# A change to a kernel

A Trainium2 kernel in raw Bass. Each change is traced through the code before it is run; then its result is given, and at the end why.

## The inputs

From the reference program:

~~~python
D_MODEL = 1024
BATCH = 1
SEQ = 512
DEPTH = 2
GRID_W = 64
CTX_LEN = 256
EPS = 1e-6
F32 = jnp.float32
N_EVEN = (DEPTH + 1) // 2
N_ODD = DEPTH // 2
DA_HEADS = 4
DA_QK_DIM = 64
DA_V_DIM = 2 * DA_QK_DIM
DA_SCALE = DA_QK_DIM ** -0.5
DA_QBLOCK = 128
ROPE_THETA = 10000.0
ROPE_PAIRS = DA_QK_DIM // 4
DA_QW = DA_HEADS * 2 * DA_QK_DIM
DA_VW = DA_HEADS * DA_V_DIM
DA_IN = 2 * DA_QW + DA_VW
GDN_HEADS = 4
GDN_DK = 128
GDN_DV = 128
GDN_CONV = 4
GDN_CHUNK = 64
GDN_W = GDN_HEADS * GDN_DK
GDN_VW = GDN_HEADS * GDN_DV
GDN_IN = 2 * GDN_W + 2 * GDN_VW + 4 * GDN_HEADS
L0_IN = DA_IN + GDN_IN
MIX0_OUT = DA_VW + GDN_VW
LRU_WIDTH = D_MODEL
LRU_BLOCKS = 8
LRU_BW = LRU_WIDTH // LRU_BLOCKS
LRU_CONV = 4
LRU_C = 8.0
FFN_HIDDEN = int(math.ceil(8 * D_MODEL / 3 / 256)) * 256
kernel_name = "hybrid_diffattn_gdn_rglru_prefix_dit"
~~~

The reference program's inputs, by name, type and shape:

~~~text
x: float32 [1, 512, 1024]
c: float32 [1, 1024]
ctx: float32 [1, 256, 1024]
c_ctx: float32 [1024]
ev_norm1: float32 [1, 1024]
ev_norm2: float32 [1, 1024]
ev_ada_w: float32 [1, 1024, 6144]
ev_ada_b: float32 [1, 6144]
ev_w_in: float32 [1, 1024, 3600]
ev_w_out: float32 [1, 1024, 1024]
ev_q_norm: float32 [1, 64]
ev_k_norm: float32 [1, 64]
ev_lam_q1: float32 [1, 64]
ev_lam_k1: float32 [1, 64]
ev_lam_q2: float32 [1, 64]
ev_lam_k2: float32 [1, 64]
ev_sub_norm: float32 [1, 128]
ev_gdn_conv: float32 [1, 4, 1536]
ev_gdn_a_log: float32 [1, 2, 4]
ev_gdn_dt_bias: float32 [1, 2, 4]
ev_gdn_o_norm: float32 [1, 128]
ev_ffn_w_gu: float32 [1, 1024, 5632]
ev_ffn_w_down: float32 [1, 2816, 1024]
od_norm1: float32 [1, 1024]
od_norm2: float32 [1, 1024]
od_ada_w: float32 [1, 1024, 6144]
od_ada_b: float32 [1, 6144]
od_w_in: float32 [1, 1024, 2048]
od_conv_w: float32 [1, 4, 1024]
od_conv_b: float32 [1, 1024]
od_w_r: float32 [1, 2, 8, 128, 128]
od_b_r: float32 [1, 2, 1024]
od_w_i: float32 [1, 2, 8, 128, 128]
od_b_i: float32 [1, 2, 1024]
od_lam: float32 [1, 2, 1024]
od_w_out: float32 [1, 1024, 1024]
od_ffn_w_gu: float32 [1, 1024, 5632]
od_ffn_w_down: float32 [1, 2816, 1024]
~~~

## The kernel

This version passes the check below. Parts that the changes do not touch are left out, as marked.

~~~python
import concourse.bass as bass
from concourse import mybir
import numpy as np
P = 128
D = 1024
KD = D // P
CT, LT = 256, 512
T = CT + LT
TC = T // 2
NTT = T // P
NCT = CT // P
CP, LP, TP = 2, 2 + CT + 2, 774
PADDED = TP - 4
F = 2816
KH = F // 2 // P
H = 4
EPS = 1e-6
LAMBDA_INIT = 0.2
GRID_W = 64
NU0 = 28
SCOLS = 16
def shape_constants():
# ... lines 23 to 44 left out
class Gemm:
    def __init__(self, name, n, k, kind, segs, after, flush=False):
        self.name, self.n, self.k, self.kind, self.segs, self.flush = name, n, k, kind, segs, flush
        self.act_out = {"both": n, "dve": 0, "act": n, "turns": n // 2}[kind]
        self.dve_out = {"both": n, "dve": n, "act": 0, "turns": n // 2}[kind]
        self.pend = None if after is None or after.flush else after.last_group
        self.last_group = segs[-1][2]
        self.ub = after.ub + after.n if after else 0
        self.ea = after.ea + after.act_out if after else 6
        self.ed = after.ed + after.dve_out if after else 6
def build(nc, A, out, stop=99, dump=None):
    f32, f32r = mybir.dt.float32, mybir.dt.float32r
    ALU, ACT, AX = mybir.AluOpType, mybir.ActivationFunctionType, mybir.AxisListType
    ds = bass.ds
    BASE = (nc.sbuf_base + 31) // 32 * 32
    place = [BASE]
    def at(off, name, shape, dt=f32):
        return nc.alloc_sbuf_tensor_at(name, [P] + list(shape), dt, offset=off)
    def region(nbytes):
        off = place[0]
        place[0] += (nbytes + 31) // 32 * 32
        return off
    R_X = region(4 * KD * T)
    R_Y = region(8 * KD * T)
    R_U = region(4 * NU0 * TP)
    R_W = region(4 * 2 * KH * P)
    R_S = region(8 * 2 * KH * P)
    R_A = region(4 * 2 * KD * P)
    X = at(R_X, "X", [KD, T])
    YH = at(R_Y, "YH", [KD, T], f32r)
    YL = at(R_Y + 4 * KD * T, "YL", [KD, T], f32r)
    U = at(R_U, "U", [NU0, TP])
    WRAW = at(R_W, "WRAW", [2, KH * P])
    WHI = at(R_S, "WHI", [2, KH * P], f32r)
    WLO = at(R_S + 4 * 2 * KH * P, "WLO", [2, KH * P], f32r)
    ARAW = at(R_A, "ARAW", [2, D])
    def small(name, shape, dt=f32):
        n = 4
        for s in shape:
            n *= s
        return at(region(n), name, shape, dt)
    CST = small("CST", [3, P])
    IDENT, ONES, HEADS = CST[:, 0, :], CST[:, 1, :], CST[:, 2, :]
    VT = small("VT", [3, P])
    SC = small("SC", [2 * KD])
    MOD = [small(f"MOD{l}", [48, 2]) for l in range(2)]
    AN = small("AN", [2, KD, 2])
    R_C = region(8 * D)
    ACC = at(R_C, "ACC", [2, D])
    EPSC = small("EPSC", [1])
    RS = at(R_U + 79872, "RS", [T])
    SQA = at(R_U + 82944, "SQA", [T])
    WSR = at(R_U + 82944, "WSR", [KD, SCOLS])
    WSH = at(R_U + 83456, "WSH", [KD, SCOLS], f32r)
    WSL = at(R_U + 83968, "WSL", [KD, SCOLS], f32r)
    SG = small("SG", [NTT, SCOLS])
    assert place[0] <= 229368, place[0]
    XTOK = at(R_U, "XTOK", [NTT, D])
    VR = at(R_U + 4 * NTT * D, "VR", [3, P])
    CR = at(R_U + 4 * NTT * D + 4 * 3 * P, "CR", [P])
    AFIRST = [at(R_Y, "AFIRST0", [6, 2 * D]), at(R_U + 28672, "AFIRST1", [2, 2 * D])]
    SQ = at(R_U + 67584, "SQ", [2, T])
    TMP = at(R_U + 67584 + 8 * T, "TMP", [2, T])
    VK = at(R_Y, "VK", [NTT, H * P])
    PR = at(R_Y + 12288, "PR", [2, 2, T])
    WT = at(R_Y + 24576, "WT", [2, T])
    ROPE = at(R_Y + 30720, "ROPE", [2, LT])
    HSQ = at(R_Y + 34816, "HSQ", [2, PADDED])
    HRS = at(R_Y + 40992, "HRS", [2, PADDED])
    GN = at(R_C, "GN", [16])
    AST = at(R_C + 64, "AST", [24, 8])
    LAM = at(R_C + 832, "LAM", [8])
    OA = at(R_U + 4 * 8 * TP, "OA", [H, T])
    CV = at(R_Y, "CV", [2, PADDED])
    KTOK = at(R_U, "KTOK", [NTT, H, P])
    VTOK = at(R_U + 12288, "VTOK", [NTT, H, P])
    OG = at(R_U + 4 * 20 * TP, "OG", [H, T])
# ... lines 122 to 125 left out
    TRI = at(R_Y + 40960, "TRI", [16, P])
    small_at = [R_C + 1024]
    def gdn_small(name):
        small_at[0] += 192
        return at(small_at[0] - 192, name, [6, 8])
    BETA, GX, GE, GZ, GZ2, GP, GG, GC, GL, EG, EGL, DEC, BEG = [gdn_small(n) for n in (
        "BETA", "GX", "GE", "GZ", "GZ2", "GP", "GG", "GC", "GL", "EG", "EGL", "DEC", "BEG")]
    ALDT = at(R_C + 1024 + 13 * 192, "ALDT", [2, 8])
    EAL = at(R_C + 1024 + 13 * 192 + 64, "EAL", [8])
    OSQ = at(R_U, "OSQ", [2, T])
    ORS = at(R_U + 8 * T, "ORS", [2, T])
    OT = at(R_U + 16 * T, "OT", [2, T])
    OGAIN = at(R_C + 4096, "OGAIN", [2])
    HH = at(R_U, "HH", [KH, T], f32r)
    HL = at(R_U + 4 * KH * T, "HL", [KH, T], f32r)
    SILU = at(R_U + 67584, "SILU", [T])
    HF = at(R_U + 67584 + 4 * T, "HF", [T])
    UG = at(R_U, "UG", [KD, LT])
    XR = at(R_U + 16384, "XR", [KD, TP])
    XC = at(R_U + 41152, "XC", [KD, TP])
    WG = at(R_U + 65920, "WG", [2, 2, KD, P])
    LB = [[at(off + 6176 * b, f"L{n}{b}", [2, PADDED]) for b, n in enumerate("RIA")]
          for off in (R_Y, R_Y + 18528, R_U + 16384)]
    LH = [at(R_Y + 37056, "LH0", [2, PADDED]), at(R_U + 16384 + 18528, "LH1", [2, PADDED])]
    LS = [at(R_C + 64 * b, f"LS{b}", [16]) for b in range(7)]
    OUTT = at(R_U, "OUTT", [LT // P, D])
    G = [nc.alloc_psum_tensor(f"G{s}", [P, 2, 512], f32) for s in range(2)]
    N = nc.alloc_psum_tensor("N", [P, 2, 512], f32)
    MA = nc.alloc_psum_tensor("MA", [P, 2, 512], f32)
    M, ADA = MA[:, 0, :], MA[:, 1, :]
    BANKS = [G[0][:, 0, :], G[0][:, 1, :], G[1][:, 0, :], G[1][:, 1, :]]
    WIN0 = Gemm("win0", NU0, KD, "both", [(0, 4, 2), (4, 8, 3), (8, 12, 4), (12, 14, None)], None)
# ... lines 158 to 169 left out
    GEMMS = [WIN0, WOUT0, GU0A, DN0A, GU0B, DN0B, WIN1X, WIN1G, WOUT1, GU1A, DN1A, GU1B, DN1B]
    sem = nc.alloc_semaphore
    cst_in, vec_in, x_in, ws_in = sem("cst_in"), sem("vec_in"), sem("x_in"), sem("ws_in")
    vr_zero, small_set = sem("vr_zero"), sem("small_set")
    vec_t, vt_set, sc_set = sem("vec_t"), sem("vt_set"), sem("sc_set")
    x_t = sem("x_t")
    raw_full = [sem("raw_full0"), sem("raw_full1")]
    hi_split, lo_split, mm_done = sem("hi_split"), sem("lo_split"), sem("mm_done")
    evac_act, evac_dve = sem("evac_act"), sem("evac_dve")
    ada_full = [sem("ada_full0"), sem("ada_full1")]
    ada_first = [sem(f"ada_first{b}") for b in range(4)]
    c_in, c_t, sqa_set = sem("c_in"), sem("c_t"), sem("sqa_set")
    ada_used, ada_red, mod_set, gain_set = sem("ada_used"), sem("ada_red"), sem("mod_set"), sem("gain_set")
    sq_done, sq_mm, rs_done, tmp_done, yh_done, yl_done = (
        sem("sq_done"), sem("sq_mm"), sem("rs_done"), sem("tmp_done"), sem("yh_done"), sem("yl_done"))
    ws_split, sg_mm, sg_set = sem("ws_split"), sem("sg_mm"), sem("sg_set")
    dump_in = sem("dump_in")
    rope_in, mask_in, ald_in = sem("rope_in"), sem("mask_in"), sem("ald_in")
    gn_set, lam_prod, lam_mm, lam_exp, lam_set = sem("gn_set"), sem("lam_prod"), sem("lam_mm"), sem("lam_exp"), sem("lam_set")
    hsq_done, hsq_mm, hln_done, hrs_done, hn_done = sem("hsq_done"), sem("hsq_mm"), sem("hln_done"), sem("hrs_done"), sem("hn_done")
    rope_sw, rope_cos, rope_done = sem("rope_sw"), sem("rope_cos"), sem("rope_done")
# ... lines 191 to 235 left out
    NVEC = len(rows) + len(halves)
    V0, V1, V2 = VT[:, 0, :], VT[:, 1, :], VT[:, 2, :]
    def wtile(w, k0, kn, col, n=P):
        return w[k0 * P:(k0 + kn) * P, :].rearrange("(k p) c -> p k c", p=P)[:, :, ds(col, n)]
    def sp_unit(sp, g, i, s, src):
        if not (isinstance(i, int) and g.ub + 2 * i + s < 2):
            sp.wait_ge(lo_split, g.ub + 2 * i + s - 1)
        sp.dma_start(WRAW[:, s, 0:g.k * P].rearrange("p (k c) -> p k c", c=P), src).then_inc(raw_full[s], 16)
    def act_hi(act, g, i, s):
        act.wait_ge(raw_full[s], 16 * (g.ub // 2 + i + 1))
        if not (isinstance(i, int) and g.ub + 2 * i + s < 2):
            act.wait_ge(mm_done, g.ub + 2 * i + s - 1)
        nc.scalar.activation(WHI[:, s, 0:g.k * P], WRAW[:, s, 0:g.k * P], ACT.Copy).then_inc(hi_split, 1)
    def act_stream(act, g, out, started=False, then=None):
        if not started:
            for s in range(2):
# ... lines 252 to 257 left out
        for s in range(2):
            if then:
                act_hi(act, then, 0, s)
            if out:
                out(g.n // 2 - 1, s)
    def sp_stream(sp, g, src, started=False):
        for i0, i1, gi in g.segs:
            def pair(i):
                for s in range(2):
                    if not (started and isinstance(i, int) and i == 0):
                        sp_unit(sp, g, i, s, src(i, s))
                    if gi is not None:
                        sp_ada(sp, gi, i - i0, s)
            first = i0
            if i0 == 0 or gi == 2:
                pair(i0)
                first = i0 + 1
            with sp.Fori(first, i1) as i:
                pair(i)
    def pe_stream(pe, g, chunks, hi, lo, ready):
        def product(i, s):
            return pe_products(s, g.k, chunks, hi, lo, ready if isinstance(i, int) and i == 0 and s == 0 else None)
        pe.wait_ge(evac_act, g.ea)
        pe.wait_ge(evac_dve, g.ed)
        def unit(i, s):
            pe.wait_ge(lo_split, g.ub + 2 * i + s + 1)
            if not (isinstance(i, int) and i == 0):
                if g.kind in ("both", "act"):
                    pe.wait_ge(evac_act, g.ea + 2 * i + s - 1)
                if g.kind in ("both", "dve"):
                    pe.wait_ge(evac_dve, g.ed + 2 * i + s - 1)
                if g.kind == "turns":
                    pe.wait_ge(evac_dve if s else evac_act, (g.ed if s else g.ea) + i)
            product(i, s).then_inc(mm_done, 1)
        pend = g.pend
        for i0, i1, gi in g.segs:
            unit(i0, 0)
            if pend is not None:
                pe_ada_sum(pe, pend)
            unit(i0, 1)
            with pe.Fori(i0 + 1, i1) as i:
                for s in range(2):
                    unit(i, s)
            pend = gi
        if g.flush and pend is not None:
            pe_ada_sum(pe, pend)
    def dve_stream(dve, g, out):
        pend = g.pend
        for i0, i1, gi in g.segs:
            for s in range(2):
                out(i0, s)
                if gi is not None:
                    dve_ada(dve, gi, 0, s)
                if pend is not None:
                    dve_mod(dve, pend)
                    pend = None
            with dve.Fori(i0 + 1, i1) as i:
                for s in range(2):
                    out(i, s)
                    if gi is not None:
                        dve_ada(dve, gi, i - i0, s)
            pend = gi
        if g.flush and pend is not None:
            dve_mod(dve, pend)
    def pool_lo(pool, g, norm=None):
        def low(i, s):
            pool.wait_ge(hi_split, g.ub + 2 * i + s + 1)
            nc.gpsimd.tensor_tensor(WLO[:, s, 0:g.k * P], WRAW[:, s, 0:g.k * P],
                                    WHI[:, s, 0:g.k * P].bitcast(f32), ALU.subtract).then_inc(lo_split, 1)
        def add(i, s):
            t0 = segs(norm)[0][0]
            u = 2 * i + s
            pool.wait_ge(sq_done, KD * norm + u + 1)
            pool.wait_ge(sqa_set, (KD + 1) * (norm - 1) + u + 1)
            nc.gpsimd.tensor_tensor(SQA[:, t0:T], SQA[:, t0:T], SQ[:, s, t0:T], ALU.add).then_inc(sqa_set, 1)
        if norm is None:
            with pool.Fori(0, g.n // 2) as i:
# ... lines 335 to 343 left out
        if norm == 3:
            pool.wait_ge(ug_set, KD)
        nc.gpsimd.memset(SQA[:], 0.0).then_inc(sqa_set, 1)
        with pool.Fori(1, g.n // 2) as i:
            for s in range(2):
# ... lines 349 to 352 left out
    def act_squares(act, g, norm):
        t0 = segs(norm)[0][0]
        def out(i, s):
            u = 2 * i + s
            act.wait_ge(evac_dve, g.ed + u + 1)
            act.wait_ge(sqa_set, (KD + 1) * (norm - 1) + u)
            nc.scalar.activation(SQ[:, s:s + 1, t0:T], X[:, ds(u, 1), t0:T], ACT.Square).then_inc(sq_done, 1)
        return out
    def pe_products(s, kn, chunks, hi, lo, ready=None):
        for k in range(kn):
            if ready:
                ready(k)
            wh, wl = WHI[:, s, k * P:(k + 1) * P], WLO[:, s, k * P:(k + 1) * P]
            for c, (t0, n) in enumerate(chunks):
                o = G[s][:, c, 0:n]
                nc.tensor.matmul(o, wl, hi[:, k, t0:t0 + n], start=k == 0, stop=False)
                nc.tensor.matmul(o, wh, lo[:, k, t0:t0 + n], start=False, stop=False)
                last = nc.tensor.matmul(o, wh, hi[:, k, t0:t0 + n], start=False, stop=k == kn - 1)
        return last
    PADS = [(0, CP), (CP + CT, LP), (LP + LT, TP)]
    pads_set = sem("pads_set")
    BOTH = [(0, TC), (TC, TC)]
    def slab(gi, k):
        w = A["ev_ada_w" if gi < 6 else "od_ada_w"][0]
        return w.rearrange("(k p) c -> p k c", p=P)[:, ds(k, 1), D * (gi % 6):D * (gi % 6 + 1)]
    def first_slab(k):
        return AFIRST[0][:, k, :] if k < 6 else AFIRST[1][:, k - 6, :]
    def sp_ada(sp, gi, j, s):
        r = 8 * (gi - 2) + 2 * j + s
        if not (isinstance(j, int) and r < 2):
            sp.wait_ge(ada_used, r - 1)
        sp.dma_start(ARAW[:, s:s + 1, :], slab(gi, 2 * j + s)).then_inc(ada_full[s], 16)
    def dve_ada(dve, gi, j, s):
        dve.wait_ge(ada_full[s], 16 * (4 * (gi - 2) + j + 1))
        if isinstance(j, int) and j == 0 and s == 0:
            dve.wait_ge(ada_red, gi)
        else:
            dve.wait_ge(ada_used, 8 * (gi - 2) + 2 * j + s)
        for c in range(2):
            if isinstance(j, int) and j == 0 and s == 0:
                last = nc.vector.tensor_scalar(ACC[:, c, :], ARAW[:, s, :], SC[:, c:c + 1], None, ALU.mult)
            else:
                last = nc.vector.scalar_tensor_tensor(ACC[:, c:c + 1, :], ARAW[:, s:s + 1, :], SC[:, ds(2 * (2 * j + s) + c, 1)],
                                                      ACC[:, c:c + 1, :], ALU.mult, ALU.add)
        last.then_inc(ada_used, 1)
    def pe_ada_sum(pe, gi):
        pe.wait_ge(ada_used, 8 * (gi - 1))
        for f in range(KD):
            for c in range(2):
                o = ADA[:, 16 * gi + 2 * f + c:16 * gi + 2 * f + c + 1]
                last = nc.tensor.matmul(o, ACC[:, c, f * P:(f + 1) * P], ONES[:, 0:1], start=True, stop=True)
        last.then_inc(ada_red, 1)
    def dve_mod(dve, gi):
        dve.wait_ge(ada_red, max(gi + 1, 2))
        l, v = gi // 6, gi % 6
        return nc.vector.tensor_tensor(
            MOD[l][:, 8 * v:8 * v + 8, :], ADA[:, 16 * gi:16 * gi + 16].rearrange("p (u c) -> p u c", c=2),
            V0[:, 32 + 48 * l + 8 * v:40 + 48 * l + 8 * v].unsqueeze(2).broadcast_to([P, KD, 2]), ALU.add).then_inc(mod_set, 1)
    def segs(n):
        return [(CT, T, 0)] if n == 3 else [(0, CT, 1), (CT, T, 0)]
    def nchunks(n):
        return [(CT, LT)] if n == 3 else BOTH
    def act_norm(act, n, between=None):
        t0 = segs(n)[0][0]
        chunks = nchunks(n)
# ... lines 418 to 424 left out
        for c, (a, m) in enumerate(chunks):
            nc.scalar.activation(RS[:, a:a + m], N[:, c, 0:m], ACT.Ln, bias=EPSC[:, 0:1], scale=1.0 / D).then_inc(rs_done, 1)
        act.wait_ge(rs_done, 3 * n + len(chunks))
        nc.scalar.activation(RS[:, t0:T], RS[:, t0:T], ACT.Exp, scale=-0.5).then_inc(rs_done, 1)
        if between:
            between()
# ... lines 431 to 436 left out
    def pe_norm_first(pe, k):
        pe.wait_ge(sq_done, k + 1)
        for c, (a, m) in enumerate(BOTH):
            last = nc.tensor.matmul(N[:, c, 0:m], ONES, SQ[:, k % 2, a:a + m], start=k == 0, stop=k == KD - 1)
        last.then_inc(sq_mm, 1)
    def pe_norm(pe, n):
        pe.wait_ge(sqa_set, (KD + 1) * n)
        for c, (a, m) in enumerate(nchunks(n)):
            last = nc.tensor.matmul(N[:, c, 0:m], ONES, SQA[:, a:a + m], start=True, stop=True)
        last.then_inc(sq_mm, 1)
    def ready_norm(pe, n):
        return lambda k: pe.wait_ge(yl_done, KD * n + k + 1)
    def dve_norm(dve, n):
        dve.wait_ge(rs_done, 3 * n + len(nchunks(n)) + 1)
        def scaled(k):
            if k >= 2:
                dve.wait_ge(yl_done, KD * n + k - 1)
            for a, b, cond in segs(n):
                last = nc.vector.scalar_tensor_tensor(TMP[:, k % 2, a:b], X[:, k, a:b], AN[:, n % 2, k, cond:cond + 1],
                                                      RS[:, a:b], ALU.mult, ALU.mult)
            last.then_inc(tmp_done, 1)
        scaled(0)
        for k in range(KD):
            if k + 1 < KD:
                scaled(k + 1)
            dve.wait_ge(yh_done, KD * n + k + 1)
            dve.wait_ge(tmp_done, KD * n + k + 1)
            for a, b, cond in segs(n):
                last = nc.vector.scalar_tensor_tensor(
                    YL[:, k, a:b], TMP[:, k % 2, a:b], MOD[n // 2][:, 24 * (n % 2) + k, cond:cond + 1],
                    YH[:, k, a:b].bitcast(f32), ALU.add, ALU.subtract)
            last.then_inc(yl_done, 1)
    def dve_gain(n):
        l = n // 2
        return nc.vector.scalar_tensor_tensor(
            AN[:, n % 2, :, :], MOD[l][:, 24 * (n % 2) + 8:24 * (n % 2) + 16, :], 1.0,
            V0[:, 8 * n:8 * n + 8].unsqueeze(2).broadcast_to([P, KD, 2]), ALU.add, ALU.mult)
    FLAT = [G[s][:].rearrange("p a b -> p (a b)") for s in range(2)]
    HC = PADDED // 2
    def act_headnorm(act, group, first, width, busy):
        nc.scalar.preload_act_table_set("natural_log_exp_and_others")
        def pair(i):
            for s in range(2):
                if not isinstance(i, int):
                    busy(i, s)
                nc.scalar.activation(HSQ[:, s:s + 1, :], U[:, ds(first + 2 * i + s, 1), CP:CP + PADDED],
                                     ACT.Square).then_inc(hsq_done, 1)
            for s in range(2):
                act.wait_ge(hsq_mm, 8 * group + 2 * i + s + 1)
                nc.scalar.activation(HRS[:, s, :].rearrange("p (a b) -> p a b", a=2), G[s][:, :, 0:HC], ACT.Ln,
                                     bias=EPSC[:, 0:1], scale=1.0 / width).then_inc(hln_done, 1)
                act.wait_ge(hln_done, 8 * group + 2 * i + s + 1)
                nc.scalar.activation(HRS[:, s, :], HRS[:, s, :], ACT.Exp, scale=-0.5).then_inc(hrs_done, 1)
        pair(0)
        with act.Fori(1, 4) as i:
            pair(i)
    def pe_headnorm(pe, group, matrix):
        with pe.Fori(0, 4) as i:
            for s in range(2):
                pe.wait_ge(hsq_done, 8 * group + 2 * i + s + 1)
                for c in range(2):
                    last = nc.tensor.matmul(G[s][:, c, 0:HC], matrix, HSQ[:, s, c * HC:(c + 1) * HC], start=True, stop=True)
                last.then_inc(hsq_mm, 1)
    def dve_headnorm(dve, group, first, i, s):
        dve.wait_ge(hrs_done, 8 * group + 2 * i + s + 1)
        u = U[:, ds(first + 2 * i + s, 1), CP:CP + PADDED]
        nc.vector.scalar_tensor_tensor(u, u, GN[:, ds(8 * group + 2 * i + s, 1)], HRS[:, s:s + 1, :],
                                       ALU.mult, ALU.mult).then_inc(hn_done, 1)
    ITEMS = [(qt, h) for qt in range(NTT) for h in range(H)]
    def qcol(qt):
        return CP + qt * P if qt < NCT else LP + (qt - NCT) * P
    def keys(qt):
        return (256, 512, NCT) if qt < NCT else (256, 1024, NTT)
    def pe_scores(pe, j):
        qt, h = ITEMS[j]
        for m in range(2):
            if j:
                pe.wait_ge(ex_done, 2 * (j - 1) + m + 1)
            r = slice(64 * m, 64 * m + 64)
            q = U[r, h, qcol(qt):qcol(qt) + P]
            last = nc.tensor.matmul(FLAT[m][:, 256:512], q, U[r, H + h, CP:CP + CT], start=True, stop=True)
            if qt >= NCT:
                last = nc.tensor.matmul(FLAT[m][:, 512:1024], q, U[r, H + h, LP:LP + LT], start=True, stop=True)
            last.then_inc(sc_mm, 1)
    def dve_softmax_max(dve, j):
        a, b, _ = keys(ITEMS[j][0])
        for m in range(2):
            dve.wait_ge(sc_mm, 2 * j + m + 1)
            nc.vector.reduce_max(AST[:, j, m:m + 1], FLAT[m][:, a:b], AX.X).then_inc(max_set, 1)
        for m in range(2):
            dve.wait_ge(max_set, 2 * j + m + 1)
            nc.vector.tensor_scalar(AST[:, j, 2 + m:3 + m], AST[:, j, m:m + 1], -0.125, None, ALU.mult).then_inc(nb_set, 1)
    def act_exp(act, j):
        a, b, _ = keys(ITEMS[j][0])
        for m in range(2):
            act.wait_ge(nb_set, 2 * j + m + 1)
            if j >= 2:
                act.wait_ge(wt_mm, j - 1)
            nc.scalar.activation(PR[:, j % 2, m, 0:b - a], FLAT[m][:, a:b], ACT.Exp, bias=AST[:, j, 2 + m:3 + m],
                                 scale=0.125, accum_out=AST[:, j, 4 + m:5 + m]).then_inc(ex_done, 1)
    def dve_combine(dve, j):
        a, b, _ = keys(ITEMS[j][0])
        n = b - a
        p0, p1 = PR[:, j % 2, 0, 0:n], PR[:, j % 2, 1, 0:n]
        dve.wait_ge(ex_done, 2 * j + 2)
        nc.vector.reciprocal(AST[:, j, 6:8], AST[:, j, 4:6]).then_inc(rec_set, 1)
        dve.wait_ge(rec_set, 3 * j + 1)
        nc.vector.tensor_scalar(AST[:, j, 7:8], AST[:, j, 7:8], LAM[:, 4:5], None, ALU.mult).then_inc(rec_set, 1)
        nc.vector.tensor_scalar(p0, p0, AST[:, j, 6:7], None, ALU.mult).then_inc(rec_set, 1)
        dve.wait_ge(rec_set, 3 * j + 3)
        nc.vector.scalar_tensor_tensor(p0, p1, AST[:, j, 7:8], p0, ALU.mult, ALU.add).then_inc(w_set, 1)
    NFLAT = N[:].rearrange("p a b -> p (a b)")
    OBANK = [M, ADA]
    def pe_weights_t(pe, j):
        _, _, kt = keys(ITEMS[j][0])
        pe.wait_ge(w_set, j + 1)
        if j:
            pe.wait_ge(wt_set, j)
        for t in range(kt):
            last = nc.tensor.transpose(NFLAT[:, t * P:(t + 1) * P], PR[:, j % 2, 0, t * P:(t + 1) * P], IDENT)
        last.then_inc(wt_mm, 1)
    def act_weights_t(act, j):
        _, _, kt = keys(ITEMS[j][0])
        act.wait_ge(wt_mm, j + 1)
        if j >= 2:
            act.wait_ge(pv_mm, j - 1)
        nc.scalar.activation(WT[:, j % 2, 0:kt * P], NFLAT[:, 0:kt * P], ACT.Copy).then_inc(wt_set, 1)
    def pe_values(pe, j):
        _, h = ITEMS[j]
        _, _, kt = keys(ITEMS[j][0])
        pe.wait_ge(wt_set, j + 1)
        if j >= 2:
            pe.wait_ge(oa_set, j - 1)
        for t in range(kt):
            last = nc.tensor.matmul(OBANK[j % 2][:, 0:P], VK[:, t, h * P:(h + 1) * P], WT[:, j % 2, t * P:(t + 1) * P],
                                    start=t == 0, stop=t == kt - 1)
        last.then_inc(pv_mm, 1)
    def act_output(act, j):
        qt, h = ITEMS[j]
        act.wait_ge(pv_mm, j + 1)
        nc.scalar.activation(OA[:, h, qt * P:(qt + 1) * P], OBANK[j % 2][:, 0:P], ACT.Copy).then_inc(oa_set, 1)
    def dve_softplus(dve, x, e, z, z2, p, done, count):
        def step(ins):
            nonlocal count
            count += 1
            ins.then_inc(done, 1)
            dve.wait_ge(done, count)
# ... lines 584 to 593 left out
    ORDER = [[0, 1, 2, 3, 4, 5], [1, 0, 5, 4, 3, 2]]
    GBANK = [[G[0][:, 0, :], G[0][:, 1, :], G[1][:, 0, :]], [G[1][:, 1, :], N[:, 0, :], N[:, 1, :]]]
    LEVELS = 7
    def heads(ap):
        return ap.rearrange("p (h c) -> p h c", c=P)
    def per_head(table, d, j):
        return table[:, j, 4 * d:4 * d + 4].unsqueeze(2).broadcast_to([P, H, P])
    def all_heads(mask):
        return mask.unsqueeze(1).broadcast_to([P, H, P])
# ... lines 603 to 621 left out
    def pe_finish(pe):
        for o in range(8):
            pe.wait_ge(osq_done, o + 1)
            if o >= 2:
                pe.wait_ge(oln_done, o - 1)
            for c in range(2):
                last = nc.tensor.matmul(G[o % 2][:, c, 0:TC], ONES, OSQ[:, o % 2, c * TC:(c + 1) * TC], start=True, stop=True)
            last.then_inc(osq_mm, 1)
# ... lines 630 to 652 left out
    MODF = [MOD[l][:].rearrange("p a b -> p (a b)") for l in range(2)]
    def dve_residual(dve, g, l, v):
        parts = ([(0, 0, CT, 0, 1), (0, CT, TC, CT, 0), (1, 0, TC, TC, 0)] if l == 0 else [(0, 0, LT, CT, 0)])
        def out(i, s):
            dve.wait_ge(mm_done, g.ub + 2 * i + s + 1)
            for c, a, b, t0, cond in parts:
                x = X[:, ds(2 * i + s, 1), t0:t0 + b - a]
                last = nc.vector.scalar_tensor_tensor(x, G[s][:, c:c + 1, a:b], MODF[l][:, ds(2 * (8 * v + 2 * i + s) + cond, 1)],
                                                      x, ALU.mult, ALU.add)
            last.then_inc(evac_dve, 1)
        dve_stream(dve, g, out)
    def ffn_tokens(l):
        return (2, 0, TC, slice(0, T)) if l == 0 else (1, 0, LT, slice(CT, T))
    def result(s, l):
        c, a, b, _ = ffn_tokens(l)
        return G[s][:, 0:c, a:b]
    def chunked(ap, l):
        return ap.rearrange("p (a b) -> p a b", a=ffn_tokens(l)[0])
    def act_gate_up(act, g, l, hb, then):
        tok = ffn_tokens(l)[3]
        def out(i, s):
            if s == 0:
                act.wait_ge(mm_done, g.ub + 2 * i + 1)
                if not (isinstance(i, int) and i == 0):
                    act.wait_ge(evac_dve, g.ed + i)
                nc.scalar.activation(chunked(SILU[:, tok], l), result(0, l), ACT.Silu).then_inc(evac_act, 1)
            else:
                act.wait_ge(evac_dve, g.ed + i + 1)
                nc.scalar.activation(HH[:, ds(i, 1), tok], HF[:, tok].unsqueeze(1), ACT.Copy).then_inc(hh_set, 1)
        act_stream(act, g, out, started=True, then=then)
    def dve_gate_up(dve, g, l, hb):
        tok = ffn_tokens(l)[3]
        def out(i, s):
            if s == 0:
                return
            dve.wait_ge(mm_done, g.ub + 2 * i + 2)
            dve.wait_ge(evac_act, g.ea + i + 1)
            if not (isinstance(i, int) and i == 0 and hb == 0):
                dve.wait_ge(hl_set, KH * hb + i)
            nc.vector.tensor_tensor(chunked(HF[:, tok], l), chunked(SILU[:, tok], l), result(1, l), ALU.mult).then_inc(evac_dve, 1)
            dve.wait_ge(hh_set, KH * hb + i + 1)
            dve.wait_ge(evac_dve, g.ed + i + 1)
            nc.vector.tensor_tensor(HL[:, ds(i, 1), tok], HF[:, tok].unsqueeze(1), HH[:, ds(i, 1), tok].bitcast(f32),
                                    ALU.subtract).then_inc(hl_set, 1)
        dve_stream(dve, g, out)
    def gate_up_src(l, half):
        w = A["ev_ffn_w_gu" if l == 0 else "od_ffn_w_gu"][0]
        return lambda i, s: wtile(w, 0, KD, F * s + KH * P * half + i * P)
    def down_src(l, half):
        w = A["ev_ffn_w_down" if l == 0 else "od_ffn_w_down"][0]
        return lambda i, s: wtile(w, KH * half, KH, (2 * i + s) * P)
    LAT = [(CT, LT)]
    FFNS = [(GU0A, DN0A, 0), (GU0B, DN0B, 0), (GU1A, DN1A, 1), (GU1B, DN1B, 1)]
    def act_ffn(act, hb):
        gu, dn, l = FFNS[hb]
        act_gate_up(act, gu, l, hb, dn)
        at_dn = GEMMS.index(dn)
        act_stream(act, dn, act_squares(act, dn, 2) if hb == 1 else None, started=True,
                   then=GEMMS[at_dn + 1] if at_dn + 1 < len(GEMMS) else None)
    def pe_ffn(pe, hb):
        gu, dn, l = FFNS[hb]
        chunks = BOTH if l == 0 else LAT
        pe_stream(pe, gu, chunks, YH, YL, ready_norm(pe, 1 + 2 * l) if hb % 2 == 0 else None)
        pe_stream(pe, dn, chunks, HH, HL, lambda k: pe.wait_ge(hl_set, KH * hb + k + 1))
    def dve_ffn(dve, hb):
        gu, dn, l = FFNS[hb]
        dve_gate_up(dve, gu, l, hb)
        dve_residual(dve, dn, l, 5)
    GB = [G[0], G[1], N, MA]
# ... lines 722 to 740 left out
        sp_stream(sp, WIN0, win0_src, started=True)
# ... lines 742 to 799 left out
    def _(pool):
        nc.gpsimd.memset(VR[:], 0.0).then_inc(vr_zero, 1)
        nc.gpsimd.memset(EPSC[:], EPS).then_inc(small_set, 1)
        pool.wait_ge(ws_split, 1)
        nc.gpsimd.tensor_tensor(WSL[:], WSR[:], WSH[:].bitcast(f32), ALU.subtract).then_inc(ws_split, 1)
        pool_lo(pool, WIN0)
        if stop == 1:
# ... lines 807 to 820 left out
        for n in range(6):
            for d in range(2):
                q, j = 2 * n + d, ORDER[d][n]
                if n:
                    pool.wait_ge(su_mm, q - 1)
                nc.gpsimd.tensor_tensor(gb["AB", d][:], all_heads(IDENT), per_head(GC, d, j), ALU.mult).then_inc(dg_set, 1)
            for d in range(2):
                q, j = 2 * n + d, ORDER[d][n]
# ... lines 829 to 881 left out
    def _(act):
        act.dma_start(XTOK[:, 0:NCT, :], A["ctx"][0].rearrange("(t p) d -> p t d", p=P)).then_inc(x_in, 16)
        act.dma_start(XTOK[:, NCT:NTT, :], A["x"][0].rearrange("(t p) d -> p t d", p=P)).then_inc(x_in, 16)
        act.wait_ge(c_t, 1)
        nc.scalar.activation(SC[:].rearrange("p (k c) -> p c k", c=2), M[:, 0:16].rearrange("p (c k) -> p c k", c=2),
                             ACT.Silu).then_inc(sc_set, 1)
        for q in range(0, 2 * NTT, 2):
            act.wait_ge(x_t, q + 1)
# ... lines 890 to 894 left out
        def first_splits():
            act.wait_ge(ws_in, 16)
            nc.scalar.activation(WSH[:], WSR[:], ACT.Copy).then_inc(ws_split, 1)
            for s in range(2):
                act_hi(act, WIN0, 0, s)
        act_norm(act, 0, first_splits)
        g = WIN0
        def out(i, s):
            act.wait_ge(mm_done, g.ub + 2 * i + s + 1)
            nc.scalar.activation(U[:, ds(2 * i + s, 1), LP + P:LP + LT], G[s][:, 1:2, 0:TC], ACT.Copy).then_inc(evac_act, 1)
        act_stream(act, g, out, started=True)
        if stop == 1:
            return
        act.wait_ge(evac_dve, g.ed + g.dve_out)
        act_headnorm(act, 0, 0, 64, lambda i, s: act.wait_ge(rope_done, 2 * i + s - 1))
        act.wait_ge(lam_mm, 1)
        nc.scalar.activation(LAM[:, 2:4], M[:, 0:2], ACT.Exp).then_inc(lam_exp, 1)
        for t in range(NTT):
            act.wait_ge(vk_t, t + 1)
            nc.scalar.activation(VK[:, t, :], N[:, t % 2, :], ACT.Copy).then_inc(vk_set, 1)
        for j in range(len(ITEMS) + 2):
            if j < len(ITEMS):
                act_exp(act, j)
            if 1 <= j <= len(ITEMS):
# ... lines 919 to 927 left out
        nc.scalar.activation(U[:, 24:28, CP:CP + PADDED], U[:, 24:28, CP:CP + PADDED], ACT.Silu)
        nc.scalar.activation(BETA[:], SG[:, :, 0:8], ACT.Sigmoid).then_inc(gate_act, 1)
        act.wait_ge(silu_done, 12)
        act_headnorm(act, 1, 12, 1, lambda i, s: act.wait_ge(hn_done, 7 + 2 * i + s))
# ... lines 932 to 991 left out
        def out(i, s):
            act.wait_ge(mm_done, WIN1X.ub + 2 * i + s + 1)
            nc.scalar.activation(XR[:, ds(2 * i + s, 1), LP + P:LP + LT], G[s][:, 1:2, 0:TC], ACT.Copy).then_inc(evac_act, 1)
        act_stream(act, WIN1X, out, started=True, then=WIN1G)
        def out(i, s):
            act.wait_ge(mm_done, WIN1G.ub + 2 * i + s + 1)
            nc.scalar.activation(UG[:, ds(2 * i + s, 1), :], G[s][:, 0:1, :], ACT.Gelu_apprx_tanh).then_inc(evac_act, 1)
# ... lines 999 to 1031 left out
        for k in range(KD):
            act.wait_ge(ug_set, k + 1)
            nc.scalar.activation(YH[:, k, CT:T], UG[:, k, :], ACT.Copy).then_inc(gyh_done, 1)
        act_stream(act, WOUT1, act_squares(act, WOUT1, 3), started=True, then=GU1A)
        act.wait_ge(evac_dve, WOUT1.ed + WOUT1.dve_out)
# ... lines 1037 to 1043 left out
    def _(pe):
        pe.wait_ge(cst_in, 16)
        pe.wait_ge(c_in, 32)
        nc.tensor.transpose(M[:, 0:16], CR[0:16, :], IDENT[0:16, 0:16]).then_inc(c_t, 1)
        pe.wait_ge(x_in, 32)
        for q in range(2 * NTT):
# ... lines 1050 to 1054 left out
            last.then_inc(x_t, 1)
        pe.wait_ge(vec_in, 16 * NVEC)
        pe.wait_ge(sc_set, 1)
        for t in range(3):
            last = nc.tensor.transpose(M[:, t * P:(t + 1) * P], VR[:, t, :], IDENT)
        last.then_inc(vec_t, 1)
        for k in range(KD):
            if k % 2 == 0:
                pe.wait_ge(ada_first[k // 2], 32)
            for f in range(2 * KD):
                last = nc.tensor.matmul(ADA[:, 2 * f:2 * f + 2], first_slab(k)[:, f * P:(f + 1) * P],
                                        SC[:, 2 * k:2 * k + 2], start=k == 0 and f == 0, stop=k == KD - 1,
                                        skip_group_check=True)
            if k == KD - 1:
                last.then_inc(ada_red, 2)
            pe_norm_first(pe, k)
        def first_ready(k):
            pe.wait_ge(yl_done, k + 1)
            if k == 0:
                pe.wait_ge(ws_split, 2)
                pe.wait_ge(vt_set, 1)
            for t in range(NTT):
                yh, yl = YH[:, k, t * P:(t + 1) * P], YL[:, k, t * P:(t + 1) * P]
                o = M[:, t * SCOLS:(t + 1) * SCOLS]
                nc.tensor.matmul(o, yl, WSH[:, k, :], start=k == 0 and t == 0, stop=False, skip_group_check=True)
                nc.tensor.matmul(o, yh, WSL[:, k, :], start=False, stop=False, skip_group_check=True)
                last = nc.tensor.matmul(o, yh, WSH[:, k, :], start=False, stop=k == KD - 1, skip_group_check=True)
            if k == KD - 1:
                last.then_inc(sg_mm, 1)
        pe_stream(pe, WIN0, BOTH, YH, YL, first_ready)
        if stop == 1:
            return
        pe.wait_ge(evac_act, WIN0.ea + WIN0.act_out)
        pe.wait_ge(evac_dve, WIN0.ed + WIN0.dve_out)
        pe_headnorm(pe, 0, HEADS)
        pe.wait_ge(lam_prod, 1)
        nc.tensor.matmul(M[:, 0:2], ONES[0:64, :], LAM[0:64, 0:2], start=True, stop=True).then_inc(lam_mm, 1)
        for t in range(NTT):
            if t >= 2:
# ... lines 1094 to 1097 left out
        pe.wait_ge(rope_done, 8)
        pe.wait_ge(vk_set, NTT)
        for j in range(len(ITEMS) + 2):
            if j < len(ITEMS):
# ... lines 1102 to 1112 left out
        for d in range(2):
            nc.tensor.matmul(M[:, 24 * d:24 * d + 24], TRI[:, d, :], GG[:, :, 4 * d:4 * d + 4], start=True, stop=True)
        nc.tensor.matmul(M[:, 48:96], ONES, GG[:], start=True, stop=True).then_inc(gate_mm, 1)
        pe.wait_ge(hn_done, 16)
        for t in range(NTT):
            for v in range(2):
# ... lines 1119 to 1122 left out
                last.then_inc(kv_t, 1)
        pe.wait_ge(kv_act, NTT)
        pe.wait_ge(kv_dve, NTT)
        def four(bank, lhs, rhs, sem_, **kw):
            for h in range(H):
                last = nc.tensor.matmul(bank[:, h * P:(h + 1) * P], lhs(h), rhs(h), start=True, stop=True)
            last.then_inc(sem_, 1)
        for n in range(6):
            for d in range(2):
# ... lines 1132 to 1134 left out
                if n:
                    pe.wait_ge(og_set, q - 1)
                    pe.wait_ge(s_set, q - 1)
                    pe.wait_ge(vn_set, q - 1)
                nc.tensor.matmul(GBANK[d][0], ONES, gb["AB", d][:].rearrange("p h c -> p (h c)"), start=True, stop=True).then_inc(row_mm, 1)
                four(GBANK[d][1], lambda h: U[:, 16 + h, c0:c0 + P], lambda h: U[:, 16 + h, c0:c0 + P], g_mm)
                four(GBANK[d][2], lambda h: U[:, 16 + h, c0:c0 + P], lambda h: U[:, 12 + h, c0:c0 + P], kq_mm)
# ... lines 1142 to 1196 left out
                    nc.tensor.matmul(o, gb["S", d][:, h, :], gb["QG", d][:, h, :], start=True, stop=False)
# ... lines 1198 to 1203 left out
        pe_finish(pe)
        pe_stream(pe, WOUT0, BOTH, YH, YL, lambda k: pe.wait_ge(oyl_done, k + 1))
        pe_norm(pe, 1)
        pe_ffn(pe, 0)
# ... lines 1208 to 1225 left out
        pe.wait_ge(sig_done, 4 * KD)
        pe_stream(pe, WOUT1, LAT, YH, YL, lambda k: pe.wait_ge(gyl_done, k + 1))
        pe_norm(pe, 3)
        pe_ffn(pe, 2)
# ... lines 1230 to 1237 left out
            last.then_inc(out_t, 1)
    @block.vector
    def _(dve):
        for q in range(1, 2 * NTT, 2):
            dve.wait_ge(x_t, q + 1)
            nc.vector.tensor_copy(X[:, 4:8, q // 2 * P:(q // 2 + 1) * P],
                                  BANKS[q % 4].rearrange("p (k c) -> p k c", c=P)).then_inc(evac_dve, 1)
        dve.wait_ge(vec_t, 1)
        nc.vector.tensor_copy(VT[:], M[:, 0:3 * P].rearrange("p (t c) -> p t c", c=P)).then_inc(vt_set, 1)
        dve.wait_ge(vt_set, 1)
        dve_mod(dve, 0)
        dve_mod(dve, 1)
        dve.wait_ge(mod_set, 2)
        dve_gain(0).then_inc(gain_set, 1)
        dve.wait_ge(gain_set, 1)
        dve_norm(dve, 0)
        dve.wait_ge(sg_mm, 1)
        nc.vector.tensor_copy(SG[:], M[:, 0:NTT * SCOLS].rearrange("p (t c) -> p t c", c=SCOLS)).then_inc(sg_set, 1)
        g = WIN0
        for a, b in PADS:
            nc.vector.memset(U[:, :, a:b], 0.0).then_inc(pads_set, 1)
        def out(i, s):
            dve.wait_ge(mm_done, g.ub + 2 * i + s + 1)
            nc.vector.tensor_copy(U[:, ds(2 * i + s, 1), CP:CP + CT], G[s][:, 0:1, 0:CT])
            nc.vector.tensor_copy(U[:, ds(2 * i + s, 1), LP:LP + P], G[s][:, 0:1, CT:TC]).then_inc(evac_dve, 1)
        dve_stream(dve, g, out)
        if stop == 1:
            return
        nc.vector.tensor_copy(GN[:, 0:4], V2[:, 48:49].broadcast_to([P, 4]))
        nc.vector.tensor_copy(GN[:, 4:8], V2[:, 49:50].broadcast_to([P, 4]))
        nc.vector.memset(GN[:, 8:12], float(P) ** -0.5)
        nc.vector.memset(GN[:, 12:16], 1.0).then_inc(gn_set, 1)
        nc.vector.tensor_tensor(LAM[:, 0:1], V2[:, 50:51], V2[:, 51:52], ALU.mult)
        nc.vector.tensor_tensor(LAM[:, 1:2], V2[:, 52:53], V2[:, 53:54], ALU.mult).then_inc(lam_prod, 1)
        dve.wait_ge(gn_set, 1)
        dve.wait_ge(rope_in, 16)
        swap = [(p + 16) % 32 for p in range(32)]
        for i in range(4):
            for s in range(2):
# ... lines 1277 to 1285 left out
                dve.wait_ge(rope_cos, 2 * i + s + 1)
                nc.vector.tensor_tensor(lat, sw, HRS[:, s:s + 1, 0:LT], ALU.add).then_inc(rope_done, 1)
        dve.wait_ge(lam_exp, 1)
        nc.vector.tensor_tensor(LAM[:, 4:5], LAM[:, 3:4], LAM[:, 2:3], ALU.subtract).then_inc(lam_set, 1)
        dve.wait_ge(lam_set, 1)
        nc.vector.tensor_scalar(LAM[:, 4:5], LAM[:, 4:5], -LAMBDA_INIT, None, ALU.add).then_inc(lam_set, 1)
        dve.wait_ge(lam_set, 2)
        for j in range(len(ITEMS) + 1):
# ... lines 1294 to 1297 left out
        if stop == 2:
            return
        dve.wait_ge(pads_set, 3)
        dve.wait_ge(oa_set, len(ITEMS))
        def conv(i):
            for s in range(2):
                cv = CV[:, s:s + 1, :]
                def tap(k):
                    return U[:, ds(12 + 2 * i + s, 1), k:k + PADDED], V2[:, ds(12 * k + 2 * i + s, 1)]
# ... lines 1307 to 1310 left out
                for a, k in enumerate((0, 1, 3)):
                    x, w = tap(k)
                    dve.wait_ge(cv_tap, 3 * (2 * i + s) + a + 1)
                    nc.vector.scalar_tensor_tensor(cv, x, w, cv, ALU.mult, ALU.add).then_inc(cv_tap if k < 3 else cv_done, 1)
        conv(0)
        with dve.Fori(1, 6) as i:
            conv(i)
        dve.wait_ge(ald_in, 32)
        nc.vector.tensor_tensor(GX[:], SG[:, :, 8:16], ALDT[:, 1, :].unsqueeze(1).broadcast_to([P, 6, 8]), ALU.add).then_inc(gate_dve, 1)
        with dve.Fori(0, 4) as i:
            for s in range(2):
# ... lines 1322 to 1337 left out
        for n in range(6):
            for d in range(2):
                q, j = 2 * n + d, ORDER[d][n]
                E, ET = gb["E", d][:], gb["ET", d][:]
# ... lines 1342 to 1350 left out
            for d in range(2):
                q, j = 2 * n + d, ORDER[d][n]
                E, ET = gb["E", d][:], gb["ET", d][:]
# ... lines 1354 to 1360 left out
            for d in range(2):
                dve.wait_ge(ab_set, 14 * n + d + 1)
                if n:
                    dve.wait_ge(su_mm, 2 * n + d - 1)
                nc.vector.tensor_tensor(gb["TB", d][:], all_heads(IDENT), gb["AB", d][:], ALU.subtract).then_inc(t_first, 1)
            for lv in range(1, LEVELS):
                for d in range(2):
                    dve.wait_ge(rp_mm, 12 * n + 2 * (lv - 1) + d + 1)
                    R = gb["RB", d][:]
                    nc.vector.tensor_tensor(R, R, heads(GBANK[d][2]), ALU.subtract).then_inc(r_upd, 1)
            for d in range(2):
                q, j = 2 * n + d, ORDER[d][n]
                S = gb["S", d][:]
                dve.wait_ge(o_mm, q + 1)
                og = OG[:, :, j * P:(j + 1) * P]
                if q:
                    dve.wait_ge(og_set, q)
                nc.vector.tensor_tensor(og, og, heads(GBANK[d][0]), ALU.add).then_inc(og_set, 1)
                nc.vector.tensor_tensor(S, S, per_head(EGL, d, j), ALU.mult).then_inc(sd_set, 1)
                dve.wait_ge(sd_set, q + 1)
                dve.wait_ge(su_mm, q + 1)
                nc.vector.tensor_tensor(S, S, heads(GBANK[d][1]), ALU.add).then_inc(s_set, 1)
        if stop == 3:
            return
# ... lines 1385 to 1406 left out
        def out(i, s):
            dve.wait_ge(mm_done, WIN1X.ub + 2 * i + s + 1)
            nc.vector.tensor_copy(XR[:, ds(2 * i + s, 1), CP:CP + CT], G[s][:, 0:1, 0:CT])
            nc.vector.tensor_copy(XR[:, ds(2 * i + s, 1), LP:LP + P], G[s][:, 0:1, CT:TC]).then_inc(evac_dve, 1)
        dve_stream(dve, WIN1X, out)
        dve.wait_ge(evac_dve, WIN1X.ed + WIN1X.dve_out)
        dve.wait_ge(evac_act, WIN1X.ea + WIN1X.act_out)
        dve.wait_ge(lpads_set, 3)
        with dve.Fori(0, KD) as k:
            xc = XC[:, ds(k, 1), CP:CP + PADDED]
            w = [V1[:, ds(74 + 8 * j + k, 1)] for j in range(4)]
            x = [XR[:, ds(k, 1), j:j + PADDED] for j in range(4)]
            nc.vector.tensor_scalar(xc, x[2], w[2], V1[:, ds(16 + k, 1)], ALU.mult, ALU.add).then_inc(lconv_tap, 1)
            for a, j in enumerate((0, 1, 3)):
                dve.wait_ge(lconv_tap, 3 * k + a + 1)
# ... lines 1422 to 1426 left out
        CTX, LATS = slice(0, CT), slice(LP - CP, LP - CP + LT)
# ... lines 1428 to 1465 left out
_INS = ["x", "c", "ctx", "c_ctx", "ev_norm1", "ev_norm2", "ev_ada_w", "ev_ada_b", "ev_w_in", "ev_w_out",
# ... lines 1467 to 1470 left out
def kernel(**inputs):
# ... lines 1472 to 1479 left out
    for name, a in given:
        arrays[f"in_{name}_dram"] = a
        aps[name] = nc.dram_tensor(f"in_{name}_dram", a.shape, _mybir.dt.from_np(a.dtype), kind="ExternalInput").ap()
    out = nc.dram_tensor("out_0_dram", (1, LT, D), _mybir.dt.float32, kind="ExternalOutput").ap()
# ... lines 1484 to 1487 left out
~~~

## The check

Each version is built for the chip and then run in the instruction-level simulator with its race detector on. The run must end, and the outputs must be finite and agree with the reference within bounds. A version can fail by a data race, a semaphore race, a deadlock, NaN or inf, wrong values, a read of memory that it has not written, or a refusal by the build. The simulator fills memory that was never written with NaN and refuses most reads of bytes that still belong to an earlier tile.

## Change 1, to the kernel above

~~~diff
--- before.py
+++ after.py
@@ -97,6 +97,7 @@
     WSR = at(R_U + 82944, "WSR", [KD, SCOLS])
     WSH = at(R_U + 83456, "WSH", [KD, SCOLS], f32r)
     WSL = at(R_U + 83968, "WSL", [KD, SCOLS], f32r)
+    SGF = at(R_U + 67584 + 8 * T, "SGF", [T])
     SG = small("SG", [NTT, SCOLS])
     assert place[0] <= 229368, place[0]
     XTOK = at(R_U, "XTOK", [NTT, D])
@@ -178,7 +179,8 @@
     evac_act, evac_dve = sem("evac_act"), sem("evac_dve")
     ada_full = [sem("ada_full0"), sem("ada_full1")]
     ada_first = [sem(f"ada_first{b}") for b in range(4)]
-    c_in, c_t, sqa_set = sem("c_in"), sem("c_t"), sem("sqa_set")
+    c_in, c_t, sqa_set, sg_t = sem("c_in"), sem("c_t"), sem("sqa_set"), sem("sg_t")
+    acc_set = sem("acc_set")
     ada_used, ada_red, mod_set, gain_set = sem("ada_used"), sem("ada_red"), sem("mod_set"), sem("gain_set")
     sq_done, sq_mm, rs_done, tmp_done, yh_done, yl_done = (
         sem("sq_done"), sem("sq_mm"), sem("rs_done"), sem("tmp_done"), sem("yh_done"), sem("yl_done"))
@@ -274,7 +276,7 @@
                 first = i0 + 1
             with sp.Fori(first, i1) as i:
                 pair(i)
-    def pe_stream(pe, g, chunks, hi, lo, ready):
+    def pe_stream(pe, g, chunks, hi, lo, ready, after_first=None):
         def product(i, s):
             return pe_products(s, g.k, chunks, hi, lo, ready if isinstance(i, int) and i == 0 and s == 0 else None)
         pe.wait_ge(evac_act, g.ea)
@@ -295,6 +297,8 @@
             if pend is not None:
                 pe_ada_sum(pe, pend)
             unit(i0, 1)
+            if after_first and i0 == 0:
+                after_first()
             with pe.Fori(i0 + 1, i1) as i:
                 for s in range(2):
                     unit(i, s)
@@ -396,7 +400,10 @@
                                                       ACC[:, c:c + 1, :], ALU.mult, ALU.add)
         last.then_inc(ada_used, 1)
     def pe_ada_sum(pe, gi):
-        pe.wait_ge(ada_used, 8 * (gi - 1))
+        if gi:
+            pe.wait_ge(ada_used, 8 * (gi - 1))
+        else:
+            pe.wait_ge(acc_set, KD)
         for f in range(KD):
             for c in range(2):
                 o = ADA[:, 16 * gi + 2 * f + c:16 * gi + 2 * f + c + 1]
@@ -1061,27 +1068,33 @@
         for k in range(KD):
             if k % 2 == 0:
                 pe.wait_ge(ada_first[k // 2], 32)
-            for f in range(2 * KD):
-                last = nc.tensor.matmul(ADA[:, 2 * f:2 * f + 2], first_slab(k)[:, f * P:(f + 1) * P],
+            for f in range(KD):
+                last = nc.tensor.matmul(ADA[:, 16 + 2 * f:18 + 2 * f], first_slab(k)[:, D + f * P:D + (f + 1) * P],
                                         SC[:, 2 * k:2 * k + 2], start=k == 0 and f == 0, stop=k == KD - 1,
                                         skip_group_check=True)
             if k == KD - 1:
-                last.then_inc(ada_red, 2)
+                last.then_inc(ada_red, 1)
             pe_norm_first(pe, k)
+        pe_ada_sum(pe, 0)
         def first_ready(k):
             pe.wait_ge(yl_done, k + 1)
             if k == 0:
                 pe.wait_ge(ws_split, 2)
-                pe.wait_ge(vt_set, 1)
-            for t in range(NTT):
-                yh, yl = YH[:, k, t * P:(t + 1) * P], YL[:, k, t * P:(t + 1) * P]
-                o = M[:, t * SCOLS:(t + 1) * SCOLS]
-                nc.tensor.matmul(o, yl, WSH[:, k, :], start=k == 0 and t == 0, stop=False, skip_group_check=True)
-                nc.tensor.matmul(o, yh, WSL[:, k, :], start=False, stop=False, skip_group_check=True)
-                last = nc.tensor.matmul(o, yh, WSH[:, k, :], start=False, stop=k == KD - 1, skip_group_check=True)
+                pe.wait_ge(rs_done, 3)
+            for c, (a, n) in enumerate(BOTH):
+                o = N[0:SCOLS, c, 0:n]
+                nc.tensor.matmul(o, WSL[:, k, :], YH[:, k, a:a + n], start=k == 0, stop=False)
+                nc.tensor.matmul(o, WSH[:, k, :], YL[:, k, a:a + n], start=False, stop=False)
+                last = nc.tensor.matmul(o, WSH[:, k, :], YH[:, k, a:a + n], start=False, stop=k == KD - 1)
             if k == KD - 1:
                 last.then_inc(sg_mm, 1)
-        pe_stream(pe, WIN0, BOTH, YH, YL, first_ready)
+        def after_first():
+            pe.wait_ge(sg_t, 1)
+            for t in range(NTT):
+                last = nc.tensor.transpose(M[:, t * SCOLS:(t + 1) * SCOLS], SGF[0:SCOLS, t * P:(t + 1) * P],
+                                           IDENT[0:SCOLS, 0:SCOLS])
+            last.then_inc(sg_mm, 1)
+        pe_stream(pe, WIN0, BOTH, YH, YL, first_ready, after_first)
         if stop == 1:
             return
         pe.wait_ge(evac_act, WIN0.ea + WIN0.act_out)
@@ -1244,6 +1257,20 @@
                                   BANKS[q % 4].rearrange("p (k c) -> p k c", c=P)).then_inc(evac_dve, 1)
         dve.wait_ge(vec_t, 1)
         nc.vector.tensor_copy(VT[:], M[:, 0:3 * P].rearrange("p (t c) -> p t c", c=P)).then_inc(vt_set, 1)
+        for k in range(KD):
+            if k % 2 == 0:
+                dve.wait_ge(ada_first[k // 2], 32)
+            if k == 0:
+                dve.wait_ge(sc_set, 1)
+            else:
+                dve.wait_ge(acc_set, k)
+            for c in range(2):
+                if k == 0:
+                    last = nc.vector.tensor_scalar(ACC[:, c, :], first_slab(k)[:, 0:D], SC[:, c:c + 1], None, ALU.mult)
+                else:
+                    last = nc.vector.scalar_tensor_tensor(ACC[:, c, :], first_slab(k)[:, 0:D], SC[:, 2 * k + c:2 * k + c + 1],
+                                                          ACC[:, c, :], ALU.mult, ALU.add)
+            last.then_inc(acc_set, 1)
         dve.wait_ge(vt_set, 1)
         dve_mod(dve, 0)
         dve_mod(dve, 1)
@@ -1252,7 +1279,7 @@
         dve.wait_ge(gain_set, 1)
         dve_norm(dve, 0)
         dve.wait_ge(sg_mm, 1)
-        nc.vector.tensor_copy(SG[:], M[:, 0:NTT * SCOLS].rearrange("p (t c) -> p t c", c=SCOLS)).then_inc(sg_set, 1)
+        nc.vector.tensor_copy(SGF[0:SCOLS].rearrange("p (a b) -> p a b", a=2), N[0:SCOLS, :, 0:TC]).then_inc(sg_t, 1)
         g = WIN0
         for a, b in PADS:
             nc.vector.memset(U[:, :, a:b], 0.0).then_inc(pads_set, 1)
@@ -1261,6 +1288,8 @@
             nc.vector.tensor_copy(U[:, ds(2 * i + s, 1), CP:CP + CT], G[s][:, 0:1, 0:CT])
             nc.vector.tensor_copy(U[:, ds(2 * i + s, 1), LP:LP + P], G[s][:, 0:1, CT:TC]).then_inc(evac_dve, 1)
         dve_stream(dve, g, out)
+        dve.wait_ge(sg_mm, 2)
+        nc.vector.tensor_copy(SG[:], M[:, 0:NTT * SCOLS].rearrange("p (t c) -> p t c", c=SCOLS)).then_inc(sg_set, 1)
         if stop == 1:
             return
         nc.vector.tensor_copy(GN[:, 0:4], V2[:, 48:49].broadcast_to([P, 4]))
~~~

### Trace

1. The diff, hunk by hunk.
- `SGF = at(R_U + 67584 + 8 * T, ...)`: a new [T] fp32 alias inside R_U, no new region.
- `sg_t`, `acc_set`: two new semaphores.
- `pe_stream`: `after_first` hook, called after `unit(i0, 1)` of the first segment.
- `pe_ada_sum`: for `gi == 0` waits `acc_set >= KD`.
- PE prologue: slab matmuls only for ADA columns 16 to 31, `ada_red` +1; then `pe_ada_sum(pe, 0)` for columns 0 to 15, `ada_red` +1. `first_ready` writes `N[0:16]` instead of M; `vt_set` wait replaced by `rs_done >= 3`. `after_first` transposes SGF into M and increments `sg_mm`.
- DVE: accumulates slab halves into ACC; copies N to SGF with `sg_t`; the SG copy moves after `dve_stream` behind `sg_mm >= 2`.

2. Place of SGF. T = 768, so the offset is 67584 + 6144 = 73728 and the size 3072: bytes 73728 to 76800 of R_U. TMP sits at the same 73728, length 6144. Also U starts at R_U with 28 rows of 774 * 4 = 3096 bytes, 86688 in all. U row 23 spans 71208 to 74304 and row 24 spans 74304 to 77400. So SGF lies over TMP, the end of U row 23 and most of U row 24.

3. Question: is TMP still in use when SGF is written? The copy follows `dve.wait_ge(sg_mm, 1)`. That increment is on the last k = 7 matmul of `first_ready`, after `yl_done >= 8`. YL[7] is made after `yh_done`, so both readers of TMP are finished. This one closes at `pe.wait_ge(yl_done, k + 1)`.

4. ACC chain. DVE trip k = 0 waits `ada_first[0] >= 32` and `sc_set >= 1`, and writes ACC[:,0] and ACC[:,1] with `tensor_scalar`; +1. Trip k = 1 waits `acc_set >= 1`; trip 4 waits `ada_first[2]` and `acc_set >= 4`; trip 7 waits `acc_set >= 7` and leaves 8. PE's `acc_set >= 8` precedes its read of ACC. The next writer is `dve_ada` for gi = 2, which waits `ada_red >= 2`. The second increment is on the last matmul of `pe_ada_sum(0)`, so the read is finished. The ACC reuse is ordered.

5. Are the AFIRST bytes still there for DVE? AFIRST0 is in R_Y (49152 bytes, all of YH and YL); AFIRST1 spans R_U 28672 to 45056. YL and U pads are written by DVE itself later. TMP, which precedes `yh_done`, follows `dve_mod(0)`, which waits `ada_red >= 2`, hence `acc_set` 8. The YH writer is in the left-out part of `act_norm`, so its exact wait is unseen; that leaves no finding.

6. PSUM bank ADA. Slab matmuls use `start` only at k = 0, f = 0, and the last is k = 7. Then `pe_ada_sum(0)` sets `start=True` per column. The Trainium skill (PSUM page) says a first matmul clears bits over the bank, not data, and columns 16 to 31 accumulate no more. `dve_mod(0)` and `dve_mod(1)` wait for 2. The values survive.

7. PSUM bank N. `first_ready` at k = 0 waits `rs_done >= 3`: two Ln reads of N, then one Exp, are done before the write. `N[0:16, c, 0:384]` fits 512 columns, with one group per bank, start at k = 0 and stop at k = 7. The stationary operand is [128, 16], so the output has 16 partitions. DVE reads it after `sg_mm >= 1`. Ordered.

8. M. VT's read of M completes before the later `sg_t` increment on DVE, and PE waits `sg_t` before transposing into M, so the removed `vt_set` wait costs nothing there. Each transpose takes [16, 128] with a 16 by 16 identity and gives [128, 16] at columns 16t. `sg_mm` reaches 2, and the SG copy waits for 2. PE next uses M for `lam_mm`, after `lam_prod`, which DVE issues behind that copy.

9. Progress. PE runs `unit(0, 0)`, then `unit(0, 1)`, then waits `sg_t`. DVE's `sg_t` needs only `sg_mm >= 1`, from inside `unit(0, 0)`. No cycle appears.

10. Neighbours of the SGF copy on DVE. Quoting:
`nc.vector.tensor_copy(SGF[0:SCOLS]...).then_inc(sg_t, 1)`
then at once
`for a, b in PADS: nc.vector.memset(U[:, :, a:b], 0.0).then_inc(pads_set, 1)`.
PADS is (0, 2), (258, 260), (772, 774), over all 28 rows. Does any pad fall in 73728 to 76800?
- Row 23, columns 772 and 773: 71208 + 3088 = 74296 to 74304, SGF elements 142 and 143.
- Row 24, columns 0 and 1: 74304 to 74312, elements 144 and 145.
- Row 24, columns 258 and 259: 74304 + 1032 = 75336 to 75344, elements 402 and 403.
- Row 24, column 772 starts at 77392, past the end; row 23, column 258 at 72240, before the start.
So six elements per partition are overwritten, partitions 0 to 15 included.

11. Is PE's read of them ordered before the memsets? The reader is `nc.tensor.transpose(M[...], SGF[0:SCOLS, t * P:(t + 1) * P], ...)` in `after_first`, behind `pe.wait_ge(sg_t, 1)`. Trip t = 1 reads elements 128 to 255, which include 142 to 145; t = 3 reads 384 to 511, which include 402 and 403. PE announces the end of these reads by `sg_mm` 2. DVE waits for 2 only after `dve_stream(dve, g, out)`, long behind the memsets. Between the copy and the memsets there is no wait at all. In the other direction PE waits on `sg_t`, an increment on the copy that precedes the memsets, and not on `pads_set`. Between the memsets and the transposes neither order is enforced. The Trainium skill's overview says engines run in parallel and synchronize only through semaphores. This is an unordered write and read of the same SBUF bytes.

12. The other overlap, evacuation into U rows 23 and 24: those copies wait `mm_done` 24 and 25, from matmuls issued on PE after the transposes. The skill's TensorE page has matmuls completing in program order, so these are ordered. The pads are the sole trouble.

13. If the memsets land first, SG gets zeros for tokens 142 to 145 and 402, 403, so gate values would be wrong; that follows from the same fault and depends on timing. The race exists on every schedule, since nothing orders the pair, and a race detector is on. Nothing printed fails earlier: the ACC, ADA, N and M accesses are ordered and the operands fit. The forecast is a data race on SGF between the DVE pad memsets of U and the PE transposes.

Verdict before the run: it fails with a data race (chance of passing: 4 in 100).

### Result

The version failed with a data race.

~~~text
RaceCondition: Single-core race (core 0)
WRITE(U_52) without proper synchronization with prior op WRITE(SGF_70) which is DVE instruction #59, but this WRITE is only synchronized with DVE instructions through #58.
Prior Instruction I-10942 : DVE TensorCopy wait:S[sg_mm]>=1 out=[dt.float32@SGF_70_set:[[768, 16], [1, 768]]] in=[dt.float32@N_set:[[1024, 16], [512, 2], [1, 384]]]  update:S[sg_t]++1
Current Instruction I-10943 : DVE Memset out=[dt.float32@U_52_set:[[21672, 128], [774, 28], [1, 2]]] mode=Const constant=0  update:S[pads_set]++1
~~~

## Trying a fix

Step 10 already found this: six SGF elements lie under pads of U, with no wait after the copy. The message's pair is WRITE(SGF_70), DVE #59, against the memset I-10943 of columns 0 and 1, synchronized only through #58. SGF needs bytes outside U; the WRAW tails, unused by WIN0, fit.

~~~diff
--- before.py
+++ after.py
@@ -98,5 +98,5 @@
     WSH = at(R_U + 83456, "WSH", [KD, SCOLS], f32r)
     WSL = at(R_U + 83968, "WSL", [KD, SCOLS], f32r)
-    SGF = at(R_U + 67584 + 8 * T, "SGF", [T])
+    SGF = WRAW[:, :, KD * P:KH * P]
     SG = small("SG", [NTT, SCOLS])
     assert place[0] <= 229368, place[0]
@@ -1092,5 +1092,5 @@
             pe.wait_ge(sg_t, 1)
             for t in range(NTT):
-                last = nc.tensor.transpose(M[:, t * SCOLS:(t + 1) * SCOLS], SGF[0:SCOLS, t * P:(t + 1) * P],
+                last = nc.tensor.transpose(M[:, t * SCOLS:(t + 1) * SCOLS], SGF[0:SCOLS, t // 3, t % 3 * P:(t % 3 + 1) * P],
                                            IDENT[0:SCOLS, 0:SCOLS])
             last.then_inc(sg_mm, 1)
@@ -1280,5 +1280,5 @@
         dve_norm(dve, 0)
         dve.wait_ge(sg_mm, 1)
-        nc.vector.tensor_copy(SGF[0:SCOLS].rearrange("p (a b) -> p a b", a=2), N[0:SCOLS, :, 0:TC]).then_inc(sg_t, 1)
+        nc.vector.tensor_copy(SGF[0:SCOLS, :, :], N[0:SCOLS, :, 0:TC]).then_inc(sg_t, 1)
         g = WIN0
         for a, b in PADS:
~~~

WIN0 touches only columns 0 to 1023 of each WRAW half; the tails hold 2 by 384 values, exactly T, and no pad reaches them. Their next printed writer is DN0A's weight load, behind lo_split counts that follow the transposes through mm_done. No space is added. The risks are a left-out user of the tails or sg_mm, and a fault in the new N products that the race hid; both look small. Chance of passing: 85 in 100.

The patched version passed the check.

The run confirms that SGF in the WRAW tails removes the overlap with the pads; it was not run on a chip. The patch cures the fault, adds no wait and no space, and keeps all of the change. That DN0A is the tails' next writer rests partly on left-out Gemm definitions and left-out lines. Another place to mend is a `dve.wait_ge(sg_mm, 2)` just before the pad memsets, not run.

## Why change 1 failed

The rule comes from the message: issue order on DVE does not count as synchronization for two writes of the same bytes, so a wait that covers the first write, directly or through another engine, or an explicit drain, has to stand between them.

Before the change the same memsets followed `dve.wait_ge(sg_mm, 1)`, which covered the dead TMP bytes, and SG did not alias U.

For a chip, the Trainium skill's overview states that engines run in parallel unless a semaphore orders them. The PE transposes were unordered with the memsets too, so zeros could reach SG there (not run).

The trace in hindsight. Steps 10 and 11 decided it: the pad bytes inside SGF and "Between the copy and the memsets there is no wait at all."

Step 13 is false in "Nothing printed fails earlier": the copy and the first memset are reported first, a write-write pair on DVE. The trace noted the missing wait but took the PE transposes as the racing partner. That second pair was real in the code, though not named by the message; in the patched version the two no longer share bytes.

The six elements (142 to 145, 402, 403) recount correctly; the first memset alone touches 144 and 145. Step 5 rests partly on left-out lines of `act_norm`. The patched version, which keeps the ACC, ADA and N changes, clears those doubts for the simulator only.

To carry over. When a new buffer is aliased into a larger tensor, compute which of its bytes the larger tensor's writes hit, strided pad memsets included. For each write that overlaps, check for a wait that covers the new buffer's write, on the same engine too, and for an order against the buffer's readers.
